# A change to a kernel

A Trainium2 kernel in Tile for eight cores. Each change is traced through the code before it is run; then its result is given, and at the end why.

## The inputs

From the reference program:

~~~python
D_MODEL = 1024
BATCH = 1
SEQ = 128
DEPTH = 2
DEC_BATCH = 1
DEC_SEQ = 512
PAST_LEN = 128
GRID_W = 64
Q_BLOCK = 128
EPS = 1e-6
ROPE_THETA = 10000.0
N_MLA = (DEPTH + 1) // 2
N_GQA = DEPTH // 2
MLA_HEADS = 16
MLA_NOPE = 64
MLA_ROPE = 32
MLA_V = 64
Q_LORA = 384
KV_LORA = 256
KV_DIM = KV_LORA + MLA_ROPE
MLA_SCALE = 1.0 / math.sqrt(MLA_NOPE + MLA_ROPE)
GQA_HEADS = 16
GQA_KV_HEADS = 4
GQA_GROUP = GQA_HEADS // GQA_KV_HEADS
GQA_HEAD_DIM = 64
GQA_SCALE = 1.0 / math.sqrt(GQA_HEAD_DIM)
N_GROUPS = 4
EXPERTS_PER_GROUP = 4
N_EXPERTS = N_GROUPS * EXPERTS_PER_GROUP
TOP_K = 2
EXPERT_FF = 256
kernel_name = "hybrid_mla_gqa_hmoe_diffusion_step"
~~~

The reference program's inputs, by name, type and shape, before any split over the cores:

~~~text
x_prompt: bfloat16 [1, 128, 1024]
x_sample: bfloat16 [1, 512, 1024]
cache_mla: bfloat16 [1, 1, 128, 288]
cache_gqa: bfloat16 [1, 1, 128, 2, 4, 64]
c: bfloat16 [1, 1024]
c_ctx: bfloat16 [1024]
ada_w: bfloat16 [2, 1024, 6144]
ada_b: bfloat16 [2, 6144]
norm_mix: bfloat16 [2, 1024]
norm_ffn: bfloat16 [2, 1024]
mla_w_dq: bfloat16 [1, 1024, 384]
mla_q_norm: bfloat16 [1, 384]
mla_w_uq: bfloat16 [1, 384, 1536]
mla_w_dkv: bfloat16 [1, 1024, 288]
mla_kv_norm: bfloat16 [1, 256]
mla_w_uk: bfloat16 [1, 256, 16, 64]
mla_w_uv: bfloat16 [1, 256, 16, 64]
mla_w_o: bfloat16 [1, 1024, 1024]
gqa_w_qkv: bfloat16 [1, 1024, 1536]
gqa_q_norm: bfloat16 [1, 64]
gqa_k_norm: bfloat16 [1, 64]
gqa_w_o: bfloat16 [1, 1024, 1024]
moe_w_group: bfloat16 [2, 1024, 4]
moe_b_group: bfloat16 [2, 4]
moe_w_expert: bfloat16 [2, 1024, 16]
moe_b_expert: bfloat16 [2, 16]
moe_w_gate: bfloat16 [2, 16, 1024, 256]
moe_w_up: bfloat16 [2, 16, 1024, 256]
moe_w_down: bfloat16 [2, 16, 256, 1024]
final_norm: bfloat16 [1024]
~~~

## The kernel

This version passes the check below. Parts that the changes do not touch are left out, as marked.

~~~python
import numpy as np
import concourse.bass as bass
from concourse import mybir
from concourse.kernels.custom_comms.mesh import (
    tile_mesh_allgather_device,
    tile_mesh_alltoall_device,
)
ALL = ("core_a", "core_b", "hbm")
RG = [list(range(8))]
BF = mybir.dt.bfloat16
HF = mybir.dt.float16
F32 = mybir.dt.float32
I32 = mybir.dt.int32
ACT = mybir.ActivationFunctionType
ALU = mybir.AluOpType
AX = mybir.AxisListType
EPS = 1e-6
D = 1024
NT = 80
CAP = 32
def input_shard_spec():
    return {
        "x_prompt": (None, ALL, None),
        "x_sample": (None, ALL, None),
        "cache_gqa": (None, None, None, None, ("core_a", "core_b"), None),
        "mla_w_uq": (None, None, ALL),
        "mla_w_uk": (None, None, ALL, None),
        "mla_w_uv": (None, None, ALL, None),
    }
def rope_tables(rot_dim):
    t = np.arange(512)
    axis_dim = rot_dim // 2
    inv = np.power(np.float32(10000.0), -np.arange(0, axis_dim, 2, dtype=np.float32) / np.float32(axis_dim))
    ang = np.concatenate([(t // 64).astype(np.float32)[:, None] * inv, (t % 64).astype(np.float32)[:, None] * inv], axis=-1)
    ang = np.repeat(ang.T, 2, axis=0)
    return np.cos(ang).astype(np.float32), np.sin(ang).astype(np.float32)
def kernel(tc, ins, outs):
    nc = tc.nc
    import ml_dtypes
    SYNC = mybir.DependencyInfo(mybir.DependencyClass.Sync, mybir.DependencyReason.DATA)
    NOSYNC = mybir.DependencyInfo(mybir.DependencyClass.NoSync, mybir.DependencyReason.DATA)
    def after(insts, dep, info=SYNC):
        for i in insts if isinstance(insts, list) else [insts]:
            tc.add_manual_dep(i.ins, dep.ins.name, info, reason="order")
    SM = 1.0 / float(np.sqrt(96.0))
# ... lines 46 to 75 left out
    with (
        tc.tile_pool(name="w", bufs=1) as wp,
        tc.tile_pool(name="s", bufs=1) as sp,
        tc.tile_pool(name="tmp", bufs=2) as tp,
        tc.tile_pool(name="psa", bufs=2, space=bass.MemoryType.PSUM) as psa,
        tc.tile_pool(name="psb", bufs=4, space=bass.MemoryType.PSUM) as psb,
    ):
        def pA():
            return psa.tile([128, 2, 512], F32, name="pa", tag="a")
        def pB(shape=(128, 512), dtype=F32):
            return psb.tile(list(shape), dtype, name="pb", tag="b")
        ld = nc.sync.dma_start
        pid = nc.sync.partition_id()
        vec = wp.tile([128, 128], BF, name="vec")
        vab = wp.tile([96, 128], BF, name="vab")
        cstt = wp.tile([128, 384], BF, name="cstt")
        iota = wp.tile([NT, CAP * 16], BF, name="iota")
        csth = wp.tile([128, 384], HF, name="csth")
        xin = wp.tile([NT, D], BF, name="xin")
        rows = lambda a: a.rearrange("(c p) n -> p c n", p=128)
        ld(out=vec[0:8, :], in_=ins["c_ctx"].rearrange("(c p) -> c p", p=128))
        ld(out=vec[8:16, :], in_=ins["c"][0].rearrange("(c p) -> c p", p=128))
        ld(out=cstt[:, 0:256], in_=cst_d[:, 0:256])
        awe, awl = [None, None], [None, None]
        def load_ada_early(l):
            awe[l] = wp.tile([128, 8, 256], BF, name=f"awe{l}", tag="awe")
            return [ld(out=awe[l][:], in_=rows(ins["ada_w"][l])[:, :, bass.ds(pid * 256, 256)])]
        def load_ada_late(l):
            awl[l] = (sp if l else wp).tile([128, 8, 512], BF, name=f"awl{l}", tag="kvA" if l else "awl0")
            return [ld(out=awl[l][:, 4 * i:4 * i + 4, :], in_=rows(ins["ada_w"][l])[:, 4 * i:4 * i + 4, bass.ds(pid * 512 + 2048, 512)]) for i in range(2)]
        ld(out=xin[0:16, :], in_=ins["x_prompt"][0])
        ld(out=xin[16:80, :], in_=ins["x_sample"][0])
        load_ada_early(0)
        ld(out=vab[:], in_=ins["ada_b"].rearrange("l (j p) -> (l j) p", p=128))
        ld(out=vec[16:32, :], in_=ins["norm_mix"].rearrange("l (c p) -> (l c) p", p=128))
        ld(out=vec[56:59, :], in_=ins["mla_q_norm"][0].rearrange("(c p) -> c p", p=128))
        ld(out=vec[59:61, :], in_=ins["mla_kv_norm"][0].rearrange("(c p) -> c p", p=128))
        ld(out=vec[32:48, :], in_=ins["norm_ffn"].rearrange("l (c p) -> (l c) p", p=128))
# ... lines 114 to 118 left out
        wdq = wp.tile([128, 8, 384], BF, name="wdq")
        wdkv = wp.tile([128, 8, 288], BF, name="wdkv")
        ld_wdkv = ld(out=wdkv[:], in_=rows(ins["mla_w_dkv"][0]))
        ld(out=csth[:], in_=csth_d[:])
        ld_wdq = [ld(out=wdq[:, 4 * i:4 * i + 4, :], in_=rows(ins["mla_w_dq"][0])[:, 4 * i:4 * i + 4, :]) for i in range(2)]
        mck = wp.tile([128, NT], F32, name="mck")
        ld(out=mck[64:128, :], in_=mla_k_d[bass.ds(pid, 1)].rearrange("o a b -> (o a) b"))
        wuq = wp.tile([128, 3, 192], BF, name="wuq")
        wuk = wp.tile([128, 2, 128], BF, name="wuk")
        wuv = wp.tile([128, 2, 128], BF, name="wuv")
        cm = wp.tile([128, 288], BF, name="cm")
        mcq = wp.tile([128, 512], F32, name="mcq")
        ld(out=wuq[:], in_=rows(ins["mla_w_uq"][0]))
        ld(out=cm[:], in_=ins["cache_mla"][0, 0])
        ld(out=wuk[:], in_=ins["mla_w_uk"][0].rearrange("(c p) h n -> p c (h n)", p=128))
        ld(out=wuv[:], in_=ins["mla_w_uv"][0].rearrange("(c p) h n -> p c (h n)", p=128))
        ld(out=mcq[:], in_=mla_q_d[:])
        late = []
        wr = wp.tile([128, 2, 8, 20], BF, name="wr")
        rb = wp.tile([1, 2, 20], BF, name="rb")
        def load_router():
            r = [ld(out=cstt[:, 256:384], in_=cst_d[:, 256:384]), ld(out=iota[:], in_=iota_d[:])]
            for l in range(2):
                r.append(ld(out=wr[:, l, :, 0:4], in_=rows(ins["moe_w_group"][l])))
                r.append(ld(out=wr[:, l, :, 4:20], in_=rows(ins["moe_w_expert"][l])))
                r.append(ld(out=rb[:, l, 0:4], in_=ins["moe_b_group"][l:l + 1, :]))
                r.append(ld(out=rb[:, l, 4:20], in_=ins["moe_b_expert"][l:l + 1, :]))
            return r
        wo, wg, wu, wd = [], [], [], []
        def load_wo(l):
            nm = ("mla_w_o", "gqa_w_o")[l]
            wo.append(wp.tile([128, 8, D], BF, name=f"wo{l}", tag="wo"))
            return [ld(out=wo[l][:, 2 * i:2 * i + 2, :], in_=rows(ins[nm][0][256 * i:256 * i + 256, :])) for i in range(4)]
        def expert(nm, l, e):
            return ins[nm][l].rearrange("e (c p) n -> p e c n", p=128)[:, bass.ds(e, 1)].rearrange("p o c n -> p (o c) n")
        def load_moe(l, e):
            if e == 0:
                moe_tiles(l)
            return [
                ld(out=wg[l][:, e], in_=expert("moe_w_gate", l, pid * 2 + e)),
                ld(out=wu[l][:, e], in_=expert("moe_w_up", l, pid * 2 + e)),
            ]
        def moe_tiles(l):
            wg.append(wp.tile([128, 2, 8, 256], BF, name=f"wg{l}", tag="wg"))
            wu.append(wp.tile([128, 2, 8, 256], BF, name=f"wu{l}", tag="wu"))
            wd.append(wp.tile([128, 2, 2, D], BF, name=f"wd{l}", tag="wd"))
        def load_down(l):
            r = []
            for e in range(2):
                r.append(ld(out=wd[l][:, e], in_=expert("moe_w_down", l, pid * 2 + e)))
            return r
        kc = wp.tile([128, 2, 64], BF, name="kc")
        gcs = wp.tile([128, 2, NT], HF, name="gcs")
        wqkv = []
        def load_gqa(i):
            wv = rows(ins["gqa_w_qkv"][0])
            col = 512 * i
            r = []
            tag = ("wqkv", "kvA", "awl0")[i]
            wqkv.append((sp if tag == "kvA" else wp).tile([128, 8, 512], BF, name=f"wqkv{i}", tag=tag))
            for j in range(2):
                r.append(ld(out=wqkv[i][:, 4 * j:4 * j + 4, :], in_=wv[:, 4 * j:4 * j + 4, col:col + 512]))
            if i == 0:
                r.append(ld(out=gcs[:], in_=gqa_cs_d[bass.ds(pid, 1)].rearrange("o p a t -> (o p) a t")))
                r.append(ld(out=kc[:], in_=ins["cache_gqa"][0, 0, :, :, 0, :]))
            return r
        ident = cstt[:, 0:128]
        bones = cstt[:, 128:256]
        identh = csth[:, 0:128]
        perm = csth[:, 128:256]
        swap = csth[:, 256:384]
        wz = wp.tile([128, 512], BF, name="wz")
        nc.vector.memset(wz[:], 0.0)
        def keep_busy(n, dep=None, info=NOSYNC):
            ps = pB()
            for i in range(n):
                m = nc.tensor.matmul(ps[:], lhsT=wz[:, 0:128], rhs=wz[:], start=True, stop=True)
                if dep is not None:
                    after(m, dep, info if i == 0 else NOSYNC)
                dep = m
            return dep
        ones = wp.tile([128, 128], BF, name="ones")
        nc.vector.memset(ones[:], 1.0)
        sd = wp.tile([33, NT], HF, name="sd")
        nc.vector.memset(sd[:], 0.0)
        shp = {}
        for key in ((0, 1), (1, 0), (1, 1)):
            shp[key] = wp.tile([128, 8, 33], HF, name=f"shp{key[0]}{key[1]}")
            nc.gpsimd.memset(shp[key][:], 0.0)
        qT = [sp.tile([128, 640], HF, name=f"qT{h}") for h in range(2)]
        kT = [sp.tile([128, 768], HF, name=f"kT{h}") for h in range(2)]
# ... lines 210 to 212 left out
        qTg = [sp.tile([128, 640], HF, name=f"qg{h}") for h in range(2)]
        kTg = sp.tile([128, 768], HF, name="kg")
        epst = wp.tile([128, 1], F32, name="epst")
        nc.vector.memset(epst[:], EPS)
        last_act = [None]
        def act(out, in_, func, **kw):
            i = nc.scalar.activation(out=out, in_=in_, func=func, **kw)
            last_act[0] = i
            return i
        def table(name):
            i = nc.scalar.preload_act_table_set(name)
            if last_act[0] is not None:
                after(i, last_act[0], NOSYNC)
            last_act[0] = i
            return i
        LNEXP = "natural_log_exp_and_others"
# ... lines 229 to 231 left out
        sT = wp.tile([128, 8, 2], HF, name="sT")
# ... lines 233 to 235 left out
        def ada_part(aw, nj, l, name):
            ps = pB((128, nj, 2))
            for j in range(nj):
                for k in range(8):
                    pe = nc.tensor.matmul(ps[:, j, :], lhsT=aw[:, k, 128 * j:128 * j + 128], rhs=sT[:, k, :], start=(k == 0), stop=(k == 7))
            mine = sp.tile([128, nj * 2], F32, name=f"m{name}{l}")
            i = nc.vector.tensor_copy(mine[:], ps[:].rearrange("p j v -> p (j v)"))
            return mine, i, pe
        def ada_gather(mine, nj, l, name):
            every = sp.tile([128, 8, nj * 2], F32, name=f"e{name}{l}")
            tile_mesh_allgather_device(tc, every[:], mine[:], "R p f -> S p R f", replica_groups=RG)
            return every
        early, late_m = [None, None], [None, None]
        def bias_mod(every, nj, l, j0, name):
            m = sp.tile([128, 8 * nj, 2], F32, name=f"{name}{l}")
            nc.vector.tensor_tensor(out=m[:], in0=every[:].rearrange("p r (j v) -> p (r j) v", v=2), in1=vabt[:, 48 * l + j0:48 * l + j0 + 8 * nj].unsqueeze(2).to_broadcast([128, 8 * nj, 2]), op=ALU.add)
            return m
        def scale_of(m, j, gcol, name):
            a = sp.tile([128, 8, 2], F32, name=name)
            gg = vt[:, gcol:gcol + 8].unsqueeze(2).to_broadcast([128, 8, 2])
            nc.vector.scalar_tensor_tensor(out=a[:], in0=m[:, j:j + 8, :], scalar=1.0, in1=gg, op0=ALU.add, op1=ALU.mult)
            return a
        keep_busy(4)
        x = sp.tile([128, 8, NT], F32, name="x")
# ... lines 260 to 262 left out
        sq0 = tp.tile([128, 8, NT], BF, name="nmsq")
        act(sq0[:], xps[:], ACT.Square)
        nc.vector.tensor_copy(x[:], xps[:])
        shift, scale, gate = {}, {}, {}
# ... lines 267 to 274 left out
        vt = wp.tile([128, 64], F32, name="vt")
# ... lines 276 to 278 left out
        vabt = wp.tile([128, 96], F32, name="vabt")
        nc.vector.tensor_copy(vabt[:], vpb[:])
        PARTS = ((1, 16, 64), (0, 0, 16))
        def rinv_of(ps_ap, dim, shape, name):
            lnv = tp.tile(shape, F32, name=name + "l")
            act(lnv[:], ps_ap, ACT.Ln, bias=epst[0:shape[0], :], scale=1.0 / dim)
            r = tp.tile(shape, F32, name=name + "r")
            act(r[:], lnv[:], ACT.Exp, scale=-0.5)
            return r
        last_pe = [None]
        def rms_rinv(src, n, dim, name, step=8):
            sq = tp.tile([128, n, NT], BF, name=name + "sq")
            ps = pB((128, NT))
            for c0 in range(0, n, step):
                c1 = min(n, c0 + step)
                act(sq[:, c0:c1, :], src[:, c0:c1, :], ACT.Square)
                for c in range(c0, c1):
                    last_pe[0] = nc.tensor.matmul(ps[:], lhsT=ones[:], rhs=sq[:, c, :], start=(c == 0), stop=(c == n - 1))
            return rinv_of(ps[:], dim, [128, NT], name)
        def scaled(l, i, out):
            for k, o in enumerate(out):
                for v, t0, n in PARTS:
                    (nc.vector if n > 16 else nc.gpsimd).tensor_tensor(out=o[:, :, t0:t0 + n], in0=x[:, 4 * k:4 * k + 4, t0:t0 + n], in1=scale[l, i][:, 4 * k:4 * k + 4, v:v + 1].to_broadcast([128, 4, n]), op=ALU.mult)
        def stats(rows=True, cols=True, between=None):
            sq = tp.tile([128, 8, NT], BF, name="nmsq")
            ps = pB((128, NT)) if rows else None
            pc = pB((80, 1)) if cols else None
            for k in range(2):
                act(sq[:, 4 * k:4 * k + 4, :], x[:, 4 * k:4 * k + 4, :], ACT.Square)
                for c in range(4 * k, 4 * k + 4):
                    if ps is not None:
                        last_pe[0] = nc.tensor.matmul(ps[:], lhsT=ones[:], rhs=sq[:, c, :], start=(c == 0), stop=(c == 7))
                    if cols:
                        last_pe[0] = nc.tensor.matmul(pc[:], lhsT=sq[:, c, :], rhs=ones[:, 0:1], start=(c == 0), stop=(c == 7))
                if k == 0 and between is not None:
                    between()
            rc = rf = None
            if ps is not None:
                lnr = tp.tile([128, NT], F32, name="lnr")
                act(lnr[:], ps[:], ACT.Ln, bias=epst[:], scale=1.0 / D)
            if rows:
                act(sd[0:1, 0:16], lnr[0:1, 0:16], ACT.Exp, scale=0.5)
                act(sd[32:33, 16:80], lnr[32:33, 16:80], ACT.Exp, scale=0.5)
            if cols:
                lnc = tp.tile([80, 1], F32, name="lnc")
                rc = tp.tile([80, 1], F32, name="rc")
                act(lnc[:], pc[:], ACT.Ln, bias=epst[0:80, :], scale=1.0 / D)
                act(rc[:], lnc[:], ACT.Exp, scale=-0.5)
            if ps is not None:
                rf = tp.tile([128, NT], F32, name="rf")
                act(rf[:], lnr[:], ACT.Exp, scale=-0.5)
            sf = None
            if not cols:
                sf = tp.tile([128, NT], HF, name="sf")
                act(sf[:], lnr[:], ACT.Exp, scale=0.5)
            return rc, rf, sf
        shr, swr = {}, {}
        def pad_shift(l, i):
            return nc.vector.tensor_copy(shp[l, i][:, :, 0::32], shift[l, i])
        def moe_rows(l, dep):
            pr = pB((33, 20))
            pin = lambda m: after(m, dep, NOSYNC)
            for c in range(8):
                m = nc.tensor.matmul(pr[:], lhsT=shp[l, 1][:, c, :], rhs=wr[:, l, c, :], start=(c == 0), stop=False)
                pin(m)
            m = nc.tensor.matmul(pr[:], lhsT=ones[0:1, 0:33], rhs=rb[:, l, :], start=False, stop=True)
            pin(m)
            ps = [pB((33, 512)) for _ in range(2)]
            for c in range(8):
                m = nc.tensor.matmul(ps[c // 4][:, 128 * (c % 4):128 * (c % 4) + 128], lhsT=shp[l, 1][:, c, :], rhs=identh, start=True, stop=True)
                pin(m)
            shr[l] = sp.tile([33, 1024], HF, name=f"shr{l}", tag="shr")
            swr[l] = sp.tile([33, 20], HF, name=f"swr{l}", tag="swr")
            nc.vector.tensor_copy(swr[l][:], pr[:])
            def copies():
                for h in range(2):
                    act(shr[l][:, 512 * h:512 * h + 512], ps[h][:], ACT.Copy)
            return copies
        def add_gated(l, i, c0, c1, ap):
            t = tp.tile([128, 8, NT], F32, name="gt", tag="f", bufs=5)
            for v, t0, n in PARTS:
                nc.vector.tensor_tensor(out=t[:, c0:c1, t0:t0 + n], in0=ap[:, :, t0:t0 + n], in1=gate[l, i][:, c0:c1, v:v + 1].to_broadcast([128, c1 - c0, n]), op=ALU.mult)
            nc.vector.tensor_tensor(out=x[:, c0:c1, :], in0=x[:, c0:c1, :], in1=t[:, c0:c1, :], op=ALU.add)
        def attention(qT, kT, V, rows, oS, early=None, prepare=None):
            mneg = tp.tile([128, 2, 5], HF, name="mneg")
            on = tp.tile([128, 5, 2, 64], HF, name="on")
            po, pTs = {}, {}
            prev = [None]
            def chain(m):
                if prev[0] is not None:
                    after(m, prev[0], NOSYNC)
                prev[0] = m
            def busy(n):
                for _ in range(n):
                    chain(nc.tensor.matmul(pd[0][:], lhsT=wz[:, 0:128], rhs=wz[:], start=True, stop=True))
            def scores(h, t):
                ps = pA().rearrange("p a f -> p (a f)")
                lt = qT[h][:, 128 * t:128 * t + 128]
                if t < 4:
                    chain(nc.tensor.matmul(ps[:, 0:512], lhsT=lt, rhs=kT[h][:, 0:512], start=True, stop=True))
                    chain(nc.tensor.matmul(ps[:, 512:640], lhsT=lt, rhs=kT[h][:, 512:640], start=True, stop=True))
                    w = 640
                else:
                    chain(nc.tensor.matmul(ps[:, 0:128], lhsT=lt, rhs=kT[h][:, 640:768], start=True, stop=True))
                    w = 128
                nc.vector.tensor_reduce(out=mneg[:, h, t:t + 1], in_=ps[:, 0:w], axis=AX.X, op=ALU.max, negate=True)
            def bias_row(h):
                pm = pB((1, 640), HF)
                for t in range(5):
                    chain(nc.tensor.transpose(pm[:, 128 * t:128 * t + 128], mneg[:, h, t:t + 1], identh))
                row = qT[h][rows:rows + 1, :]
                if h:
                    nc.vector.tensor_copy(row, pm[:])
                else:
                    nc.vector.tensor_copy(row[:, 0:320], pm[:, 0:320])
                    act(row[:, 320:640], pm[:, 320:640], ACT.Copy)
            def weights(h, t):
                ps = pA()[:, 0, :] if h and t % 2 == 0 else pB()
                w, q0 = (512, 0) if t < 5 else (128, 512)
                chain(nc.tensor.matmul(ps[:, 0:w], lhsT=kT[h][:, 128 * t:128 * t + 128], rhs=qT[h][:, q0:q0 + w], start=True, stop=True))
                pTs[h, t] = tp.tile([128, 512], HF, name="pT", bufs=4)
                act(pTs[h, t][:, 0:w], ps[:, 0:w], ACT.Exp)
            def values(h, t):
                if t == 0:
                    po[h] = pB((128, 5, 65))
                w, q0 = (512, 0) if t < 5 else (128, 512)
                for j in range(w // 128):
                    chain(nc.tensor.matmul(po[h][:, q0 // 128 + j, :], lhsT=pTs[h, t][:, 128 * j:128 * j + 128], rhs=V(t, h), start=(t == 0 and j == 0), stop=(t == 5)))
            def divide(h):
                rec = tp.tile([128, 5], F32, name="rec")
                nc.vector.reciprocal(rec[:], po[h][:, :, 64])
                nc.vector.tensor_tensor(out=on[:, :, h, :], in0=po[h][:, :, 0:64], in1=rec[:].unsqueeze(2).to_broadcast([128, 5, 64]), op=ALU.mult)
# ... lines 411 to 452 left out
            for t in range(5):
                pe = nc.tensor.transpose(pt[:, t, :], on[:, t, :, :].rearrange("p h d -> p (h d)"), identh)
            last_pe[0] = keep_busy(6, pe)
            nc.vector.tensor_copy(oS[:, :, 16:80], pt[:, 0:4, :].rearrange("p a (b t) -> p (a b) t", t=64))
            return act(oS[:, :, 0:16], pt[:, 4, :].rearrange("p (s t) -> p s t", t=16), ACT.Copy)
        def out_proj(l, oS, fill):
            oR = sp.tile([128, 8, NT], HF, name=f"oR{l}", tag="oR")
            tile_mesh_alltoall_device(tc, oR[:], oS[:], "R p S t -> S p R t", replica_groups=RG)
            fill()
            for h in range(2):
                ps = pB((128, 4, NT))
                for c in range(4 * h, 4 * h + 4):
                    for s in range(8):
                        mm = nc.tensor.matmul(ps[:, c % 4, :], lhsT=wo[l][:, s, 128 * c:128 * c + 128], rhs=oR[:, s, :], start=(s == 0), stop=(s == 7))
                add_gated(l, 0, 4 * h, 4 * h + 4, ps[:])
            return mm
        def moe(l, during=None, during_route=None, during_send=None, after_y=None, on_return=None):
            xs = [sp.tile([128, 4, NT], HF, name=f"xsm{l}{k}", tag=f"hm{k}") for k in range(2)]
            scaled(l, 1, xs)
            rc, rf, _ = stats()
            if during_route is not None:
                during_route()
            ps, pta = pB((80, 20)), pA()
            for c in range(8):
                nc.tensor.matmul(ps[:], lhsT=xs[c // 4][:, c % 4, :], rhs=wr[:, l, c, :], start=(c == 0), stop=False)
                pe = nc.tensor.matmul(pta[0:80, c // 4, 128 * (c % 4):128 * (c % 4) + 128], lhsT=xs[c // 4][:, c % 4, :], rhs=identh, start=(c % 4 == 0), stop=False)
            keep_busy(2, pe)
            nc.tensor.matmul(ps[:], lhsT=sd[:], rhs=swr[l][:], start=False, stop=True)
            for h in range(2):
                pe = nc.tensor.matmul(pta[0:80, h, :], lhsT=sd[:], rhs=shr[l][:, 512 * h:512 * h + 512], start=False, stop=True)
            keep_busy(3, pe)
            lg = tp.tile([80, 20], F32, name="lg")
            st = tp.tile([80, 8], F32, name="st")
            m8 = tp.tile([80, 8], F32, name="m8")
            ex = tp.tile([80, 20], F32, name="ex")
            oh = tp.tile([80, 4], F32, name="oh")
            el = tp.tile([80, 16], F32, name="el")
            sel = tp.tile([80, 16], BF, name="sel")
            nc.vector.tensor_scalar(out=lg[:], in0=ps[:], scalar1=rc[:, 0:1], scalar2=None, op0=ALU.mult)
            nc.vector.tensor_reduce(out=st[:, 0:1], in_=lg[:, 0:4], axis=AX.X, op=ALU.max)
            nc.vector.tensor_scalar(out=oh[:], in0=lg[:, 0:4], scalar1=st[:, 0:1], scalar2=1.0, op0=ALU.is_ge, op1=ALU.subtract)
            nc.vector.scalar_tensor_tensor(out=el[:].rearrange("p (g e) -> p g e", e=4), in0=oh[:].unsqueeze(2).to_broadcast([80, 4, 4]), scalar=1e30, in1=lg[:, 4:20].rearrange("p (g e) -> p g e", e=4), op0=ALU.mult, op1=ALU.add)
            nc.vector.max(out=m8[:], in_=el[:])
            nc.vector.tensor_scalar(out=sel[:], in0=el[:], scalar1=m8[:, 1:2], scalar2=None, op0=ALU.is_ge)
            ht = sp.tile([80, 1024], HF, name=f"ht{l}", tag="ht")
# ... lines 498 to 502 left out
            code = tp.tile([80, 16], BF, name="code")
            nc.vector.tensor_tensor(out=code[:], in0=pc[:, 0:16], in1=sel[:], op=ALU.mult)
            Sx = sp.tile([80, 2, 16, 8, 2], HF, name=f"Sx{l}", tag="Sx")
            nc.vector.tensor_tensor(out=Sx[:].rearrange("p k s r e -> p (k s) (r e)"), in0=iota[:].rearrange("p (f e) -> p f e", e=16), in1=code[:].unsqueeze(1).to_broadcast([80, CAP, 16]), op=ALU.is_equal)
            cnt = sp.tile([1, 17], I32, name=f"cnt{l}", tag="cnt")
            nc.vector.tensor_reduce(out=cnt[:, 16:17], in_=pc[0:1, 16:32], axis=AX.X, op=ALU.max)
            nc.vector.tensor_copy(cnt[:, 0:16], pc[0:1, 16:32])
            hS = [sp.tile([128, 8, 4 * 64], HF, name=f"hS{l}{k}", tag=f"hS{k}") for k in range(2)]
            hR = [sp.tile([128, 8, 4 * 64], HF, name=f"hR{l}{k}", tag=f"hR{k}") for k in range(2)]
            for c in range(8):
                pg = pB()
                mm = nc.tensor.matmul(pg[:], lhsT=ht[:, 128 * c:128 * c + 128], rhs=Sx[:].rearrange("p k s r e -> p (r e) (k s)"), start=True, stop=True)
                o = hS[c // 4][:].rearrange("p r (c f) -> p c r f", c=4)[:, c % 4]
                i_ = pg[:].rearrange("p (r f) -> p r f", r=8)
                if c % 2 == 0:
                    sent = nc.vector.tensor_copy(o, i_)
                else:
                    act(o, i_, ACT.Copy)
            if during_send is not None:
                during_send()
            else:
                keep_busy(8, mm)
            with tc.collective(replica_groups=RG, shared_outs=[h[:] for h in hR], sems=2) as cc:
                for k in range(2):
                    cc.remote_dma_broadcast_einops(hR[k][:], hS[k][:], remote_sem=cc.sems[k], rearrange="R p S f -> S p R f")
                for k in range(2):
                    cc.wait_inc(cc.sems[k], 16, acquire=[hR[k][:]])
            after(nc.vector.tensor_scalar(out=st[:, 1:2], in0=st[:, 0:1], scalar1=-1.0, scalar2=None, op0=ALU.mult), sent, NOSYNC)
            act(ex[:, 0:4], lg[:, 0:4], ACT.Exp, bias=st[:, 1:2], accum_out=st[:, 2:3])
            after(nc.vector.tensor_scalar(out=st[:, 3:4], in0=m8[:, 0:1], scalar1=-1.0, scalar2=None, op0=ALU.mult), sent, NOSYNC)
            act(ex[:, 4:20], el[:], ACT.Exp, bias=st[:, 3:4])
            act(st[:, 4:5], m8[:, 1:2], ACT.Exp, bias=st[:, 3:4])
            nc.vector.scalar_tensor_tensor(out=st[:, 5:6], in0=st[:, 4:5], scalar=1.0, in1=st[:, 2:3], op0=ALU.add, op1=ALU.mult)
            nc.vector.reciprocal(st[:, 6:7], st[:, 5:6])
            cmb = tp.tile([80, 16], F32, name="cmb")
            nc.vector.scalar_tensor_tensor(out=cmb[:], in0=ex[:, 4:20], scalar=st[:, 6:7], in1=sel[:], op0=ALU.mult, op1=ALU.mult)
            tb = table("silu_and_others")
            overflow(l, xs, rf, code, cmb, cnt)
            rv = [h[:].rearrange("p r (c e k s) -> p c e k r s", c=4, e=2, k=2) for h in hR]
            gp = [pA() for _ in range(2)]
            gu = [gp[i // 2][:, i % 2, :].rearrange("p (j n) -> p j n", j=2) for i in range(4)]
            def gemm(ef, h):
                nonlocal during
                e, f = ef // 2, ef % 2
                for c in range(4 * h, 4 * h + 4):
                    for j, w in ((0, wg), (1, wu)):
                        mm = nc.tensor.matmul(gu[ef][:, j, :], lhsT=w[l][:, e, c, 128 * f:128 * f + 128], rhs=rv[h][:, c % 4, e], start=(c == 0 and j == 0), stop=(c == 7 and j == 1))
                        if during is not None:
                            during(mm)
                            during = None
            for ef in range(4):
                gemm(ef, 0)
            Wx = tp.tile([80, 2, 2, 8, 16], HF, name="Wx", bufs=1)
# ... lines 556 to 562 left out
            U = sp.tile([128, 4, 80], HF, name=f"U{l}", tag="U")
            nc.vector.tensor_copy(U[:], pu[:])
            hid = []
            yS = [sp.tile([128, 2, D], BF, name=f"yS{l}{e}", tag=f"hS{e}") for e in range(2)]
            yR = [sp.tile([128, 2, D], BF, name=f"yR{l}{e}", tag=f"yR{e}") for e in range(2)]
            def hidden(ef):
                sg = tp.tile([128, 256], BF, name="sg")
                sgi = act(sg[:], gu[ef][:, 0, :], ACT.Silu)
                after(sgi, tb, NOSYNC)
                hd = sp.tile([128, 256], BF, name=f"hid{l}{ef}", tag=f"hid{ef}")
                nc.vector.tensor_tensor(out=hd[:], in0=gu[ef][:, 1, :], in1=sg[:], op=ALU.mult)
                hid.append(hd)
            def down(e):
                for k in range(2):
                    for n in range(2):
                        ps = pB()
                        for f in range(2):
                            i_y = nc.tensor.matmul(ps[:], lhsT=hid[2 * e + f][:, 128 * k:128 * k + 128], rhs=wd[l][:, e, f, 512 * n:512 * n + 512], start=(f == 0), stop=(f == 1))
                        if n == 0:
                            nc.vector.tensor_copy(yS[e][:, k, 0:512], ps[:])
                        else:
                            act(yS[e][:, k, 512:1024], ps[:], ACT.Copy)
                return i_y
            gemm(0, 1)
# ... lines 587 to 593 left out
            hidden(3)
            i_y = down(1)
            table(LNEXP)
            if after_y is not None:
                after_y()
            else:
                keep_busy(4, i_y)
            pieces = ((0, 0, 2), (1, 0, 1), (1, 1, 2))
            with tc.collective(replica_groups=RG, shared_outs=[yR[e][:, k0:k1, :] for e, k0, k1 in pieces], sems=3) as cc:
                for sem, (e, k0, k1) in zip(cc.sems, pieces):
                    cc.remote_dma_broadcast_einops(yR[e][:, k0:k1, :].rearrange("p k d -> p (k d)"), yS[e][:, k0:k1, :].rearrange("p k d -> p (k d)"), remote_sem=sem, rearrange="R (S s) f -> S (R s) f")
                for sem, (e, k0, k1) in zip(cc.sems, pieces):
                    cc.wait_inc(sem, 16, acquire=[yR[e][:, k0:k1, :]])
            pxa = pA()
            px = [pxa[:, i, 0:320].rearrange("p (c t) -> p c t", t=NT) for i in range(2)]
            for e in range(2):
                for k in range(2):
                    for c in range(8):
                        mm = nc.tensor.matmul(px[c // 4][:, c % 4, :], lhsT=yR[e][:, k, 128 * c:128 * c + 128], rhs=U[:, 2 * e + k, :], start=(e == 0 and k == 0 and c % 4 == 0), stop=(e == 1 and k == 1 and c % 4 == 3))
                        if on_return is not None and e == 1:
                            on_return(mm)
                            on_return = None
            keep_busy(4, mm)
            for h in range(2):
                add_gated(l, 1, 4 * h, 4 * h + 4, px[h])
        def overflow(l, xs, rf, code, cmb, cnt):
            v = nc.values_load(cnt[0:1, 16:17], min_val=0, max_val=NT)
            with tc.If(v > CAP):
                wo_ = tp.tile([80, 16], F32, name="ovw", tag="ovw", bufs=1)
                nc.vector.tensor_scalar(out=wo_[:], in0=code[:], scalar1=float(CAP), scalar2=None, op0=ALU.is_gt)
                ovb = tp.tile([80, 16], HF, name="ovb", tag="ovb", bufs=1)
                nc.vector.tensor_tensor(out=ovb[:], in0=wo_[:], in1=cmb[:], op=ALU.mult)
                hm = [tp.tile([128, 4, NT], HF, name=f"ovhm{k}", tag=f"ovhm{k}", bufs=1) for k in range(2)]
                for k in range(2):
                    nc.vector.tensor_tensor(out=hm[k][:], in0=xs[k][:], in1=rf[:].unsqueeze(1).to_broadcast([128, 4, NT]), op=ALU.mult)
                    for vv, t0, n in PARTS:
                        nc.vector.tensor_tensor(out=hm[k][:, :, t0:t0 + n], in0=hm[k][:, :, t0:t0 + n], in1=shift[l, 1][:, 4 * k:4 * k + 4, vv:vv + 1].to_broadcast([128, 4, n]), op=ALU.add)
                acc = tp.tile([128, 8, NT], F32, name="ovacc", tag="f", bufs=5)
                nc.vector.memset(acc[:], 0.0)
                with tc.For_i(0, 16, 1) as e:
                    g_ = sp.tile([128, 8, 256], BF, name="ovg", tag="hS0")
                    u_ = sp.tile([128, 8, 256], BF, name="ovu", tag="hS1")
                    d_ = sp.tile([128, 2, D], BF, name="ovd", tag="yR0")
                    nc.sync.dma_start(out=g_[:], in_=expert("moe_w_gate", l, e))
                    nc.sync.dma_start(out=u_[:], in_=expert("moe_w_up", l, e))
                    nc.sync.dma_start(out=d_[:], in_=expert("moe_w_down", l, e))
                    col = tp.tile([80, 128], HF, name="ovc", tag="ovc", bufs=1)
                    nc.vector.tensor_copy(col[:], ovb[:, bass.ds(e, 1)].to_broadcast([80, 128]))
                    pw = pB()
                    nc.tensor.matmul(pw[:, 0:NT], lhsT=col[:], rhs=identh[0:80, 0:80], start=True, stop=True)
                    wb = tp.tile([128, NT], F32, name="ovwb", tag="ovwb", bufs=1)
                    nc.vector.tensor_copy(wb[:], pw[:, 0:NT])
                    hd = tp.tile([128, 2, NT], BF, name="ovh", tag="ovh", bufs=1)
                    for f in range(2):
# ... lines 648 to 651 left out
                        sg = tp.tile([128, NT], F32, name="ovs", tag="ovs", bufs=1)
# ... lines 653 to 668 left out
        h0 = sp.tile([128, 8, NT], HF, name="h0")
        r0 = rinv_of(ss0[:], D, [128, NT], "nm")
        xa = tp.tile([128, 8, NT], F32, name="xa", tag="f", bufs=5)
# ... lines 672 to 678 left out
        wkx = wp.tile([128, 8, 128], BF, name="wkx")
# ... lines 680 to 696 left out
        kvm = sp.tile([128, 6, NT], HF, name="kvm")
        nc.gpsimd.memset(kvm[:, 5, :], 0.0)
        t1 = tp.tile([128, NT], F32, name="kr1")
        t2 = tp.tile([128, NT], F32, name="kr2")
# ... lines 701 to 709 left out
        kvA = sp.tile([128, 8, 6 * NT], HF, name="kvA", tag="kvA")
        tile_mesh_allgather_device(tc, kvA[:], kvm[:].rearrange("p j t -> p (j t)"), "R p f -> S p R f", replica_groups=RG)
        kv = kvA[:].rearrange("p r (j t) -> p r j t", t=NT)
        wqg = tp.tile([128, 3, 192], F32, name="wqg", tag="f", bufs=5)
        gq = wp.tile([128, 3], F32, name="gq")
        wqx = wp.tile([128, 3, 2, 128], HF, name="wqx")
# ... lines 716 to 728 left out
        V0 = sp.tile([128, 6, 2, 65], HF, name="V0", tag="V")
# ... lines 730 to 734 left out
        ckT = sp.tile([128, 2, 2, 128], HF, name="ckT")
# ... lines 736 to 763 left out
        t1 = tp.tile([128, 512], HF, name="t1", tag="f", bufs=5)
        t2 = tp.tile([128, 512], HF, name="t2", tag="f", bufs=5)
# ... lines 766 to 792 left out
        gate[0, 0], gate[0, 1], shift[0, 1], scale[0, 1] = m[:, 0:8, :], m[:, 24:32, :], m[:, 8:16, :], scale_of(m, 16, 32, "sc01")
        after(load_wo(0) + load_router() + load_ada_early(1) + load_ada_late(1) + load_moe(0, 0), i_kvm)
        oS = sp.tile([128, 8, NT], HF, name="oS0", tag="oS")
# ... lines 796 to 798 left out
        def fill0():
            after(load_moe(0, 1), i_os)
            mn, _, mine1_pe = ada_part(awe[1], 2, 1, "e")
            mine1.append(mn)
            moe_rows(0, mine1_pe)()
# ... lines 804 to 811 left out
        nm = sp.tile([128, 288], BF, name="nm_out")
        act(nm[:], ps[:].rearrange("p c n -> p (c n)")[:, 0:288], ACT.Copy)
        ld(out=outs[2][0, 0], in_=nm[:])
        i_mod = []
        def mod1():
            eve, evl = ada_gather(mine1[0], 2, 1, "e"), ada_gather(mine1[1], 4, 1, "l")
            m = bias_mod(eve, 2, 1, 0, "me")
            shift[1, 0], scale[1, 0] = m[:, 0:8, :], scale_of(m, 8, 24, "sc10")
            m = bias_mod(evl, 4, 1, 16, "ml")
            gate[1, 0], gate[1, 1], shift[1, 1], scale[1, 1] = m[:, 0:8, :], m[:, 24:32, :], m[:, 8:16, :], scale_of(m, 16, 40, "sc11")
            pad_shift(1, 0)
            i_mod.append(pad_shift(1, 1))
        swq = sp.tile([33, 2, 512], HF, name="swq")
        def qkv_rows(i):
            ps = pB((33, 512))
            for k in range(8):
                nc.tensor.matmul(ps[:], lhsT=shp[1, 0][:, k, :], rhs=wqkv[i][:, k, :], start=(k == 0), stop=(k == 7))
            act(swq[:, i, :], ps[:], ACT.Copy)
        def during0(first):
            after(ld_d1[1:] + load_gqa(1) + load_gqa(2), first)
        qT = qTg
        V1 = sp.tile([128, 6, 65], HF, name="V1", tag="V")
        tabs = wp.tile([128, 2, 2, NT], HF, name="tabs")
        def after_y0():
# ... lines 836 to 841 left out
            gb = wp.tile([128, 2], HF, name="gb")
            nc.vector.tensor_copy(gb[:], vt[:, 61:63])
            nc.tensor.matmul(gsw[:], lhsT=swap, rhs=gb[:], start=True, stop=True)
            gst = wp.tile([128, 2], F32, name="gst")
# ... lines 846 to 851 left out
        xs = [sp.tile([128, 4, NT], HF, name=f"xsg{k}", tag=f"hm{k}") for k in range(2)]
        sb = sp.tile([128, 8, 2 * NT], HF, name="sb")
        W = 4 * NT
        byc = lambda t, n: t[:, 0:n * NT].rearrange("p (c t) -> p c t", t=NT)
        hx = []
        def shifted():
            hs = [sp.tile([128, 4, NT], HF, name=f"hxg{k}") for k in range(2)]
            for k, o in enumerate(hs):
                for v, t0, n in PARTS:
                    nc.vector.tensor_tensor(out=o[:, :, t0:t0 + n], in0=sf[:, t0:t0 + n].unsqueeze(1).to_broadcast([128, 4, n]), in1=shift[1, 0][:, 4 * k:4 * k + 4, v:v + 1].to_broadcast([128, 4, n]), op=ALU.mult)
                nc.vector.tensor_tensor(out=o[:], in0=o[:], in1=xs[k][:], op=ALU.add)
            return hs
        def project(i, ps, h):
            for c in range(4):
                for k in range(4 * h, 4 * h + 4):
                    mm = nc.tensor.matmul(ps[:, c, :], lhsT=wqkv[i][:, k, 128 * c:128 * c + 128], rhs=(hx if i == 2 else xs)[h][:, k % 4, :], start=(k == 0 and c == 0), stop=(i == 2 and k == 7 and c == 3))
            if h and i < 2:
                for c in range(4):
                    mm = nc.tensor.matmul(ps[:, c, :], lhsT=swq[:, i, 128 * c:128 * c + 128], rhs=sd[:], start=False, stop=(c == 3))
            return mm
        def rotate(i, ps, n):
# ... lines 873 to 875 left out
            sq = tp.tile([128, W], BF, name="sqg")
            zr = sp.tile([128, W], HF, name=f"zr{i}")
            xg = sp.tile([128, W], HF, name=f"xg{i}")
            t1 = tp.tile([128, W], HF, name="t1g", tag="f", bufs=5)
            t2 = tp.tile([128, W], HF, name="t2g", tag="f", bufs=5)
            lnv = tp.tile([128, W], F32, name="lng", tag="f", bufs=5)
            rv = tp.tile([128, W], HF, name="rvg")
# ... lines 883 to 895 left out
        _, rf, sf = stats(cols=False, between=lambda: project(0, z[0], 0))
# ... lines 897 to 908 left out
        for par in range(2):
            hs = slice(64 * par, 64 * par + 64)
            o = sb[:].rearrange("p (m par two) f -> p par m two f", par=2, two=2)
            bc = lambda t: byc(t, 2)[hs].unsqueeze(2).to_broadcast([64, 2, 2, NT])
            src = byc(kz, 4)[hs, 2:4, :].unsqueeze(2).to_broadcast([64, 2, 2, NT])
            if par:
                act(o[64:128, par, :, :, NT:2 * NT], src, ACT.Copy)
            else:
                nc.gpsimd.tensor_copy(o[64:128, par, :, :, NT:2 * NT], src)
            i_sb = nc.vector.tensor_tensor(out=o[0:64, par, :, :, NT:2 * NT], in0=bc(kx), in1=bc(kr), op=ALU.mult)
        keep_busy(2, mm)
        rows1 = moe_rows(1, keep_busy(2, i_sb, SYNC))
        rq = sp.tile([128, 8, 2 * NT], HF, name="rq")
        tile_mesh_alltoall_device(tc, rq[:], sb[:], "R p S f -> S p R f", replica_groups=RG)
        vT = sp.tile([128, 640], HF, name="vT")
        def unpack(eng, o, c0, p0):
            for t0, t1, o0 in ((16, 80, 0), (0, 16, 512)):
                i = eng(out=o[:, o0:o0 + 8 * (t1 - t0)].rearrange("p (r t) -> p r t", r=8), in_=rq[p0:p0 + 64, :, c0 + t0:c0 + t1])
            return i
        i = unpack(nc.vector.tensor_copy, qT[0][0:64, :], 0, 0)
        after(load_moe(1, 0) + load_moe(1, 1) + load_down(1), i)
        after(nc.gpsimd.tensor_copy(V1[:, 0, 0:64], kc[:, 1, :]), i)
        unpack(nc.vector.tensor_copy, kTg[0:64, 128:768], NT, 0)
        unpack(nc.vector.tensor_copy, qT[1][0:64, :], 0, 64)
        unpack(lambda out, in_: act(out, in_, ACT.Copy), vT[64:128, :], NT, 64)
        gm = sp.tile([128, 128], BF, name="gm")
        def values1(chain):
            pv = pB((128, 5, 64), HF)
            for t in range(5):
                chain(nc.tensor.transpose(pv[:, t, :], vT[64:128, 128 * t:128 * t + 128], csth[64:128, 64:128]))
            act(V1[:, 1:6, 0:64], pv[:], ACT.Copy)
            pk = pB((128, 64), HF)
            chain(nc.tensor.transpose(pk[:], kTg[0:64, 640:768], identh[0:64, 0:64]))
            nc.vector.tensor_copy(gm[:, 0:64], pk[:])
            nc.gpsimd.tensor_copy(gm[:, 64:128], V1[:, 5, 0:64])
        gA = sp.tile([128, 8, 128], BF, name="gA")
        oS = sp.tile([128, 8, NT], HF, name="oS1", tag="oS")
        attention(qT, [kTg, kTg], lambda t, h: V1[:, t, :], 64, oS, rows1, values1)
        tile_mesh_allgather_device(tc, gA[:], gm[:], "R p f -> S p R f", replica_groups=RG)
        for a in range(2):
            nc.sync.dma_start(out=outs[3][0, 0, :, a, :, :], in_=gA[:].rearrange("p (j two) f -> p j two f", two=2)[:, :, 0, 64 * a:64 * a + 64])
        out_proj(1, oS, lambda: None)
        moe(1)
        xs = [sp.tile([128, 4, NT], HF, name=f"xsf{k}", tag=f"hm{k}") for k in range(2)]
        yp = pA()
        ym = sp.tile([80, 1024], BF, name="ym")
        for k in range(2):
            nc.vector.tensor_tensor(out=xs[k][:], in0=x[:, 4 * k:4 * k + 4, :], in1=vt[:, 48 + 4 * k:52 + 4 * k].unsqueeze(2).to_broadcast([128, 4, NT]), op=ALU.mult)
        rc, _, _ = stats(rows=False)
        for c in range(8):
            nc.tensor.matmul(yp[0:80, c // 4, 128 * (c % 4):128 * (c % 4) + 128], lhsT=xs[c // 4][:, c % 4, :], rhs=identh, start=True, stop=True)
        act(ym[:, 0:512], yp[0:80, 0, :], ACT.Copy, scale=rc[:, 0:1])
        nc.vector.tensor_scalar(out=ym[:, 512:1024], in0=yp[0:80, 1, :], scalar1=rc[:, 0:1], scalar2=None, op0=ALU.mult)
        yA = wp.tile([80, 8, 1024], BF, name="yA", tag="wo")
        tile_mesh_allgather_device(tc, yA[:], ym[:], "R p f -> S p R f", replica_groups=RG)
        nc.sync.dma_start(out=outs[0][0].rearrange("(r p) d -> p r d", p=16), in_=yA[0:16])
        nc.sync.dma_start(out=outs[1][0].rearrange("(r p) d -> p r d", p=64), in_=yA[16:80])
~~~

## The check

Each version is built for the chip and then run in the instruction-level simulator with its race detector on. The run must end, and the outputs must be finite and agree with the reference within bounds. A version can fail by a data race, a semaphore race, a deadlock, NaN or inf, wrong values, a read of memory that it has not written, or a refusal by the build. The simulator fills memory that was never written with NaN and refuses most reads of bytes that still belong to an earlier tile. Tile gives a tile its slot at its first write; tiles of one tag take their slots in the order in which the code first writes them, while other ready work may be reordered; a deadlock over slots is found when the kernel is built. The race detector takes semaphore waits and drains, with what follows from them, as order. Queue order serves between TensorE's matmuls and transposes, except in the row-tile case below; on another engine it does not order a compute instruction's write after an earlier compute instruction's read, whatever the distance. It also counts as data races, when nothing orders them, two engines on one PSUM bank and 32-partition quadrant, reads included; two matmuls from different row tiles of one tiling mode into one bank and quadrant; and two Pool instructions in which different Q7 cores both read or both write the same 16 partitions, the cores being counted from each operand's start partition. A wait on an engine's compute instruction covers its earlier compute instructions. Most reads of SBUF or PSUM bytes last written under another tensor's name are refused, padding included.

## Change 1, to the kernel above

~~~diff
--- before.py
+++ after.py
@@ -1,6 +1,7 @@
 import numpy as np
 import concourse.bass as bass
 from concourse import mybir
+from concourse.libnrt import ArmIdentity, get_dma_mask_from_physical
 from concourse.kernels.custom_comms.mesh import (
     tile_mesh_allgather_device,
     tile_mesh_alltoall_device,
@@ -466,7 +467,7 @@
                         mm = nc.tensor.matmul(ps[:, c % 4, :], lhsT=wo[l][:, s, 128 * c:128 * c + 128], rhs=oR[:, s, :], start=(s == 0), stop=(s == 7))
                 add_gated(l, 0, 4 * h, 4 * h + 4, ps[:])
             return mm
-        def moe(l, during=None, during_route=None, during_send=None, after_y=None, on_return=None):
+        def moe(l, during=None, during_route=None, during_send=None, after_y=None, on_return=None, final=None):
             xs = [sp.tile([128, 4, NT], HF, name=f"xsm{l}{k}", tag=f"hm{k}") for k in range(2)]
             scaled(l, 1, xs)
             rc, rf, _ = stats()
@@ -594,7 +595,9 @@
             hidden(3)
             i_y = down(1)
             table(LNEXP)
-            if after_y is not None:
+            if final is not None:
+                yp = final()
+            elif after_y is not None:
                 after_y()
             else:
                 keep_busy(4, i_y)
@@ -613,6 +616,8 @@
                         if on_return is not None and e == 1:
                             on_return(mm)
                             on_return = None
+            if final is not None:
+                return px, yp
             keep_busy(4, mm)
             for h in range(2):
                 add_gated(l, 1, 4 * h, 4 * h + 4, px[h])
@@ -927,6 +932,8 @@
             return i
         i = unpack(nc.vector.tensor_copy, qT[0][0:64, :], 0, 0)
         after(load_moe(1, 0) + load_moe(1, 1) + load_down(1), i)
+        fnr = wp.tile([80, D], BF, name="fnr", tag="awe")
+        after(ld(out=fnr[:], in_=ins["final_norm"].rearrange("(o d) -> o d", o=1).to_broadcast([80, D])), i)
         after(nc.gpsimd.tensor_copy(V1[:, 0, 0:64], kc[:, 1, :]), i)
         unpack(nc.vector.tensor_copy, kTg[0:64, 128:768], NT, 0)
         unpack(nc.vector.tensor_copy, qT[1][0:64, :], 0, 64)
@@ -948,18 +955,44 @@
         for a in range(2):
             nc.sync.dma_start(out=outs[3][0, 0, :, a, :, :], in_=gA[:].rearrange("p (j two) f -> p j two f", two=2)[:, :, 0, 64 * a:64 * a + 64])
         out_proj(1, oS, lambda: None)
-        moe(1)
-        xs = [sp.tile([128, 4, NT], HF, name=f"xsf{k}", tag=f"hm{k}") for k in range(2)]
-        yp = pA()
+        def residual():
+            xh = sp.tile([128, 8, NT], HF, name="xh", tag="oS")
+            nc.gpsimd.tensor_copy(xh[:], x[:])
+            yp = pA()
+            for c in range(8):
+                nc.tensor.matmul(yp[0:80, c // 4, 128 * (c % 4):128 * (c % 4) + 128], lhsT=xh[:, c, :], rhs=identh, start=(c % 4 == 0), stop=False)
+            return yp
+        px, yp = moe(1, final=residual)
+        ss = tp.tile([80, 4], F32, name="ssf")
         ym = sp.tile([80, 1024], BF, name="ym")
+        gts = [tp.tile([128, 4, NT], HF, name="gtf", tag="f", bufs=5) for _ in range(2)]
         for k in range(2):
-            nc.vector.tensor_tensor(out=xs[k][:], in0=x[:, 4 * k:4 * k + 4, :], in1=vt[:, 48 + 4 * k:52 + 4 * k].unsqueeze(2).to_broadcast([128, 4, NT]), op=ALU.mult)
-        rc, _, _ = stats(rows=False)
-        for c in range(8):
-            nc.tensor.matmul(yp[0:80, c // 4, 128 * (c % 4):128 * (c % 4) + 128], lhsT=xs[c // 4][:, c % 4, :], rhs=identh, start=True, stop=True)
-        act(ym[:, 0:512], yp[0:80, 0, :], ACT.Copy, scale=rc[:, 0:1])
-        nc.vector.tensor_scalar(out=ym[:, 512:1024], in0=yp[0:80, 1, :], scalar1=rc[:, 0:1], scalar2=None, op0=ALU.mult)
-        yA = wp.tile([80, 8, 1024], BF, name="yA", tag="wo")
-        tile_mesh_allgather_device(tc, yA[:], ym[:], "R p f -> S p R f", replica_groups=RG)
-        nc.sync.dma_start(out=outs[0][0].rearrange("(r p) d -> p r d", p=16), in_=yA[0:16])
-        nc.sync.dma_start(out=outs[1][0].rearrange("(r p) d -> p r d", p=64), in_=yA[16:80])
+            for v, t0, n in PARTS:
+                nc.vector.tensor_tensor(out=gts[k][:, :, t0:t0 + n], in0=px[k][:, :, t0:t0 + n], in1=gate[1, 1][:, 4 * k:4 * k + 4, v:v + 1].to_broadcast([128, 4, n]), op=ALU.mult)
+        for k in range(2):
+            for c in range(4):
+                nc.tensor.matmul(yp[0:80, k, 128 * c:128 * c + 128], lhsT=gts[k][:, c, :], rhs=identh, start=False, stop=(c == 3))
+            sq = tp.tile([80, 512], BF, name="sqf", tag="f", bufs=5)
+            act(sq[:], yp[0:80, k, :], ACT.Square, accum_out=ss[:, k:k + 1])
+            if k == 0:
+                nc.vector.tensor_scalar(out=ss[:, 2:3], in0=ss[:, 0:1], scalar1=1.0 / D, scalar2=EPS, op0=ALU.mult, op1=ALU.add)
+        act(ss[:, 3:4], ss[:, 1:2], ACT.Ln, bias=ss[:, 2:3], scale=1.0 / D)
+        rcf = tp.tile([80, 1], F32, name="rcf")
+        act(rcf[:], ss[:, 3:4], ACT.Exp, scale=-0.5)
+        for k in range(2):
+            nc.vector.scalar_tensor_tensor(out=ym[:, 512 * k:512 * k + 512], in0=yp[0:80, k, :], scalar=rcf[:, 0:1], in1=fnr[:, 512 * k:512 * k + 512], op0=ALU.mult, op1=ALU.mult)
+        yA = [wp.tile([80, 8, 512], BF, name=f"yA{k}", tag=("wo", "wg")[k]) for k in range(2)]
+        with tc.collective(replica_groups=RG, shared_outs=[t[:] for t in yA], sems=2) as cc:
+            for arm in tc.SwitchCoreId([mybir.EngineType.Pool], n=128):
+                me = arm.logical % 8
+                first = int(arm) - int(arm) % 8
+                chip = [ArmIdentity(first + i, n=128) for i in range(8)]
+                to = next(a for a in chip if a.logical == arm.logical - me)
+                for k in range(2):
+                    cc.remote_dma(yA[k][:, me, :], ym[:, 512 * k:512 * k + 512], remote_sem=cc.sems[k], pid=to.pa.pnc, routing_id=to.pa.rid, dma_engine_mask=get_dma_mask_from_physical(arm.pa.phys, to.pa.phys))
+                if me == 0:
+                    for k in range(2):
+                        cc.wait_inc(cc.sems[k], sum(get_dma_mask_from_physical(a.pa.phys, to.pa.phys).bit_count() for a in chip), acquire=[yA[k][:]])
+        for k in range(2):
+            nc.sync.dma_start(out=outs[1][0].rearrange("(r p) d -> p r d", p=64)[:, :, 512 * k:512 * k + 512], in_=yA[k][16:80])
+            nc.sync.dma_start(out=outs[0][0].rearrange("(r p) d -> p r d", p=16)[:, :, 512 * k:512 * k + 512], in_=yA[k][0:16])
~~~

### Trace

1. The hunks in order:
   - An import of `ArmIdentity` and `get_dma_mask_from_physical`.
   - `moe` gains `final`. It is called after `table(LNEXP)`, its result is kept as `yp`, and `moe` returns `px, yp` before the last `keep_busy` and `add_gated`.
   - `fnr` `[80, 1024]` BF in `wp`, tag `awe`, loaded by a Sync DMA ordered after `i`.
   - `residual()`: `xh` under tag `oS`, a Pool copy of `x`, and eight transposing matmuls into `yp`.
   - The tail: `gts` and `sq` under tag `f`, `ss`, `rcf`, `ym`, `yA[0]` under tag `wo`, `yA[1]` under tag `wg`.
   - The allgather is replaced by a collective with `SwitchCoreId` on Pool and two semaphores. Four output DMAs read the halves.

2. PSUM slots. Does `yp` living beside `pxa` exhaust `psa`? Tag `a` has 2 slots of 2 banks. In `moe`, `gp = [pA() for _ in range(2)]` holds both until the `hidden` calls have read `gu`. `residual` first writes `yp`, and then `pxa` is written. `yp` takes one `gp` slot and `pxa` takes the other. `hidden(3)` comes earlier in the code, and no later tile of tag `a` exists. The two slots suffice and no cycle forms in the printed lines.

3. Written-bits in `yp`. For c=0, `start=True` clears bank 0 over the quadrants of partitions 0–95 and writes columns 0–127. For c=1, `start=False` meets clear bits at columns 128–255 and overwrites. c=3 ends the bank, c=4 starts bank 1 and c=7 ends it. The later matmuls with `lhsT=gts[k][:, c, :]` and `start=False` meet set bits in the same columns and add. The Trainium skill's PSUM page states exactly this add-or-overwrite behaviour. No other group opens in those banks between the two, since `pxa` is the other slot. The sum is x + gate·px, transposed, as intended.

4. Operands of the residual. `xh[:, c, :]` is HF `[128, 80]` and `identh` is HF `[128, 128]`, so the output is `[80, 128]` F32. Pool reads `x` and writes `xh`, both in SBUF. The previous holder of tag `oS` is `oS1`, last read as the source of `out_proj`'s alltoall. Outside `overflow`, `x` was last written by `add_gated(1, 0, ...)`. The removed `add_gated(1, 1, ...)` means `x` does not change after the copy. Rounding `x` to HF costs about 11 bits of precision, which is finer than the BF output.

5. Engines on banks. DVE reads `px[k]` in the `pxa` banks while PE may write `yp` bank k, which lies in another slot. For k=0, PE writes `yp` bank 0 and then ACT squares it. For k=1, PE writes bank 1 while ACT may still read bank 0, which is a different bank. The DVE `scalar_tensor_tensor` reads bank 0 only after `rcf`, which needs `ss[:, 3:4]`, which needs both squares. ACT has then finished with both banks, so there is no conflict.

6. The norm. `ss[:, 0:1]` and `ss[:, 1:2]` are the half sums. DVE makes `ss[:, 2:3]` = ss0/1024 + 1e-6. ACT computes Ln(ss1/1024 + ss2), then Exp(-0.5·). That is the reciprocal RMS over 1024 columns. `accum_out` is used into unwritten `st[:, 2:3]` in `moe` as well, where the result is consumed as a plain sum. The final instruction takes one PSUM input, an SBUF `[80, 1]` scalar and `fnr`, all starting at partition 0. This is legal.

7. `fnr`. `awe` slots hold 8·256·2 = 4096 B and `fnr` needs 2048 B. `awe[1]` was last read by `ada_part` in `fill0`, in layer 0. The DMA writes all 80 rows from a repeated DRAM row, and the DMA page allows a source to repeat. It closes.

8. Tag `f`: five slots, with the largest tile 8·80·4 = 2560 B. `gts` takes 640 B twice and `sq` 1024 B twice. Four new tiles come in order, with the earlier ones finished. `yA[0]` needs 8·512·2 = 8192 B of `wo`'s 16384 B. `yA[1]` needs 8192 B of `wg`'s 2·8·256·2 = 8192 B. Growth elsewhere is a few bytes for `ssf` and `rcf`.

9. The exchange. The old line `tile_mesh_allgather_device(tc, yA[:], ym[:], "R p f -> S p R f", ...)` filled `yA` on every core. In the new code, what does each arm send, and where?
   - logical 0: `me = 0`, `to` has logical 0. It writes `yA[k][:, 0, :]` on itself.
   - logical 3: `me = 3`, `to` has logical 3 − 3 = 0. It writes `yA[k][:, 3, :]` on core 0.
   - logical 7: `me = 7`, `to` has logical 0. It writes `yA[k][:, 7, :]` on core 0.

   So the destination is always the chip's logical core 0. Core 0 receives slots 0 to 7, which is complete. Its wait sums the mask bit counts over the eight senders, once for each of the two semaphores. One semaphore carries one half, so a count cannot be met by the other half's increments.

10. Cores 1 to 7. Which instruction writes `yA[k]` there? No arm has any of them as its `to`. `wait_inc(..., acquire=[yA[k][:]])` stands under `if me == 0`, so they do not wait either. A wait would not write bytes in any case.

11. Do these cores read `yA`? The last loop is outside both the `SwitchCoreId` and the `if me == 0`:
    `nc.sync.dma_start(out=outs[1][0]..., in_=yA[k][16:80])` and the same with `yA[k][0:16]`. No condition on the core guards them. On core 1, with k=0, the DMA reads partitions 16–79 of the `wo` slot, 8192 B per partition. Those bytes were last written by `load_wo(1)` as `wo1`, whose tile covers 128 partitions × 16384 B. With k=1, it reads the `wg` slot, last written by `load_moe(1, 0)` and `load_moe(1, 1)` as `wg1`.

12. Could another writer cover them first? `shared_outs` names the destination of remote writes, and the only `remote_dma` in the block goes to `to`. `ym` is copied into no local `yA` except on core 0. The bytes therefore still carry the earlier tile's name on seven cores. The check refuses such a read, whether or not those cores' outputs are compared. This holds on every schedule.

13. Would something stop the run earlier? The builder's treatment of an arm that omits `wait_inc` is not shown, and the Trainium skill does not say. The new matmuls, activations and loads closed in steps 2 to 8. The output DMAs come at the end, so this fault is met only there.

14. Forecast: core 0's path is complete, and the PSUM accumulation is sound. The certain fault is the unconditional read of `yA[k]` on cores 1 to 7, where nothing has written it and the bytes belong to `wo1` and `wg1`. A refused read is expected first. What remains open is whether the check looks at the seven cores that do not hold the result.

Verdict before the run: it reads memory that it has not written, or goes out of bounds (chance of passing: 22 in 100).

### Result

The version read memory that it had not written, or went out of bounds.

~~~text
concourse.bass_interp.WorkerFailure: Worker process crashed during simulation: 2 (exit code 1), 3 (exit code 1), 4 (exit code 1), 5 (exit code 1), 6 (exit code 1), 7 (exit code 1), 8 (exit code 1)
Worker 2 raised RuntimeError: Attempt to read data for sbuf tensor yA0_2439 (id: 291) accessed memory that's potentially conflicting with
- wo1_1387 (line 151, id: 170)
(The other workers' errors are in this exception's `raised`, and on stderr.)
~~~

## Trying a fix

Steps 9 to 12 found this: only the chip's logical core 0 receives `yA`. Workers 2 to 8 crash, and worker 2's read of `yA0_2439` (id 291) meets bytes of `wo1_1387` (line 151, id 170). Each core stores outputs, so both halves must reach every core.

~~~diff
--- before.py
+++ after.py
@@ -984,14 +984,8 @@
         yA = [wp.tile([80, 8, 512], BF, name=f"yA{k}", tag=("wo", "wg")[k]) for k in range(2)]
         with tc.collective(replica_groups=RG, shared_outs=[t[:] for t in yA], sems=2) as cc:
-            for arm in tc.SwitchCoreId([mybir.EngineType.Pool], n=128):
-                me = arm.logical % 8
-                first = int(arm) - int(arm) % 8
-                chip = [ArmIdentity(first + i, n=128) for i in range(8)]
-                to = next(a for a in chip if a.logical == arm.logical - me)
-                for k in range(2):
-                    cc.remote_dma(yA[k][:, me, :], ym[:, 512 * k:512 * k + 512], remote_sem=cc.sems[k], pid=to.pa.pnc, routing_id=to.pa.rid, dma_engine_mask=get_dma_mask_from_physical(arm.pa.phys, to.pa.phys))
-                if me == 0:
-                    for k in range(2):
-                        cc.wait_inc(cc.sems[k], sum(get_dma_mask_from_physical(a.pa.phys, to.pa.phys).bit_count() for a in chip), acquire=[yA[k][:]])
+            for k in range(2):
+                cc.remote_dma_broadcast_einops(yA[k][:], ym[:, 512 * k:512 * k + 512], remote_sem=cc.sems[k], rearrange="R p f -> S p R f")
+            for k in range(2):
+                cc.wait_inc(cc.sems[k], 16, acquire=[yA[k][:]])
         for k in range(2):
             nc.sync.dma_start(out=outs[1][0].rearrange("(r p) d -> p r d", p=64)[:, :, 512 * k:512 * k + 512], in_=yA[k][16:80])
~~~

Each core now receives all eight slots of both halves, and each sender adds 2 to a half's semaphore, so the count of 16 covers them before the output DMAs read. The halves, the residual in PSUM and the fused final norm stay. The pattern is that of the old allgather; the risk is its use on a column slice of `ym`, or a race in the new tail that the refused read hid. Chance of passing: 85 in 100.

The patched version was refused by the build.

~~~text
ValueError: Output dimensions contain unknown symbols: ["S"]
~~~

### A second try, on top of the first

The run does not test the first cause: the patch fell short, because the build refused its pattern. In `"R p f -> S p R f"` the output names `S`, while the source `ym[:, 512 * k:512 * k + 512]` has only `p` and `f` behind `R`. The direct broadcasts in `moe` take `S` from their source, as in `"R p S f -> S p R f"`; a gather has no such axis, which is what `["S"]` in the message says. The same pattern is accepted by `tile_mesh_allgather_device`, which the kernel calls for `kvA`, `gA` and, before the change, `yA`. This repair delivers each half whole to every core, with a wait before its reader. One call of that helper per half supplies this and keeps the two tiles and their separate output DMAs.

~~~diff
--- before.py
+++ after.py
@@ -983,9 +983,6 @@
             nc.vector.scalar_tensor_tensor(out=ym[:, 512 * k:512 * k + 512], in0=yp[0:80, k, :], scalar=rcf[:, 0:1], in1=fnr[:, 512 * k:512 * k + 512], op0=ALU.mult, op1=ALU.mult)
         yA = [wp.tile([80, 8, 512], BF, name=f"yA{k}", tag=("wo", "wg")[k]) for k in range(2)]
-        with tc.collective(replica_groups=RG, shared_outs=[t[:] for t in yA], sems=2) as cc:
-            for k in range(2):
-                cc.remote_dma_broadcast_einops(yA[k][:], ym[:, 512 * k:512 * k + 512], remote_sem=cc.sems[k], rearrange="R p f -> S p R f")
-            for k in range(2):
-                cc.wait_inc(cc.sems[k], 16, acquire=[yA[k][:]])
+        for k in range(2):
+            tile_mesh_allgather_device(tc, yA[k][:], ym[:, 512 * k:512 * k + 512], "R p f -> S p R f", replica_groups=RG)
         for k in range(2):
             nc.sync.dma_start(out=outs[1][0].rearrange("(r p) d -> p r d", p=64)[:, :, 512 * k:512 * k + 512], in_=yA[k][16:80])
~~~

The helper took this pattern with an 80-partition `ym` and an `[80, 8, 1024]` destination before the change, so two calls with 512 columns each should build. Every core then owns all eight slots of `yA[0]` and `yA[1]` when the output DMAs read them. The slots are no larger than step 8 counted. The open risks are the column slice as source and a race or wrong value in the fused norm. Chance of passing: 86 in 100.

The patched version passed the check.

The pass confirms that the per-half gathers build, that the output DMAs read written bytes on all cores, and that the fused norm gives accepted values; nothing ran on a chip. The patch cures the fault but gives up the change's sends to core 0 alone. The first try's "must reach every core" goes beyond the message, which shows only that bytes read must not still belong to an earlier tile. The pass does not show whether all cores' outputs are compared.

## Why change 1 failed

The deciding rule comes from the check and the message: most reads of bytes last written under another tensor's name are refused, these output DMAs' among them, on whichever core they run. Before the change, the allgather wrote `yA` on every core, and the output DMAs waited for it, so the unguarded reads after it were safe everywhere.

On a chip nothing refuses the read: in the failing version the seven cores would store stale weights, where the patched version stores the gathered result. Core 0's reads find complete data in both (not run on a chip).

The trace in hindsight. The forecast was right by the real cause. Steps 9 to 12 decided it; steps 9, 11 and 12 hold. Step 10 is false in "so they do not wait either": `wait_inc` only declares a count, and a read after the switch waits for the largest total over the arms, to which the join pads the arms that announce less. Its finding stands, because that wait writes no bytes. Step 8's "with the earlier ones finished" cannot be fully checked, because part of `overflow`, which also uses tag `f`, is left out; its counts, 640, 1024 and 8192 B, recompute correctly. Step 4 is false in that rounding `x` to HF "costs about 11 bits": HF keeps 11 significant bits of F32's 24 and so costs 13; that this is finer than the BF output stands. Step 2 rested on partly left-out lines. The result of the change settles step 13's doubt: the build accepted arms that omit `wait_inc`. It settles part of step 14's: the other cores' reads are checked. Whether their values are compared stays open, because the patched version gives every core the gathered halves.

To carry over. When an allgather is replaced by sends to one core, list for every other core which instruction writes the receive buffer before each read of it that this core runs, and look first at the reads outside the per-core arms.
